# A change to a kernel

A Trainium2 kernel in Tile for eight cores. Each change is traced through the code before it is run; then its result is given, and at the end why.

## The reference

~~~python
import jax, jax.numpy as jnp
from jax import lax
import numpy as np
D_MODEL = 2048
BATCH = 1
SEQ = 512
DEPTH = 1
CHUNK = 64
D_MIX = D_MODEL
D_CONV = D_MIX // 2
CONV_GROUPS = 8
CONV_WIDTH = 3
D_GLA_V = D_MIX - D_CONV
GLA_HEADS = 4
GLA_DV = D_GLA_V // GLA_HEADS
GLA_DK = GLA_DV // 2
D_GLA_K = GLA_HEADS * GLA_DK
GATE_RANK = 16
GATE_NORMALIZER = 16.0
D_FF = 4 * D_MODEL
EPS = 1e-6
IN_SIZES = (D_CONV, D_CONV, D_CONV, D_GLA_K, D_GLA_K, D_GLA_V, D_GLA_V, GATE_RANK)
D_IN = sum(IN_SIZES)
kernel_name = "hymba_conv_gla_sqrelu_block"
def rmsnorm(x, g):
    xf = x.astype(jnp.float32)
    y = xf * lax.rsqrt(jnp.mean(xf * xf, axis=-1, keepdims=True) + EPS)
    return (y * g.astype(jnp.float32)).astype(x.dtype)
def group_rms(x, groups):
    xf = x.astype(jnp.float32).reshape(x.shape[:-1] + (groups, x.shape[-1] // groups))
    xf = xf * lax.rsqrt(jnp.mean(xf * xf, axis=-1, keepdims=True) + EPS)
    return xf.reshape(x.shape)
def short_conv_mixer(b_gate, c_gate, h, conv_w, conv_g):
    seq = h.shape[1]
    u = c_gate * h
    up = jnp.pad(u, ((0, 0), (CONV_WIDTH - 1, 0), (0, 0)))
    conv = sum(up[:, k:k + seq, :] * conv_w[:, k] for k in range(CONV_WIDTH))
    y = b_gate * conv
    return (group_rms(y, CONV_GROUPS) * conv_g.astype(jnp.float32)).astype(h.dtype)
def gla_chunk_causal(q, k, v, log_a):
    bsz, seq, nh, dk = q.shape
    dv = v.shape[-1]
    nc = seq // CHUNK
    f32 = jnp.float32
    q = q.astype(f32).reshape(bsz, nc, CHUNK, nh, dk) * (dk ** -0.5)
    k = k.astype(f32).reshape(bsz, nc, CHUNK, nh, dk)
    v = v.astype(f32).reshape(bsz, nc, CHUNK, nh, dv)
    la = log_a.astype(f32).reshape(bsz, nc, CHUNK, nh, dk)
    b_cum = jnp.cumsum(la, axis=2)
    b_end = b_cum[:, :, -1:]
    k_dec = k * jnp.exp(b_end - b_cum)
    kv = jnp.einsum('bnshk,bnshv->bnhkv', k_dec, v)
    decay = jnp.exp(b_end[:, :, 0])
    def step(state, xs):
        q_c, dec_c, kv_c = xs
        state = dec_c[..., None] * state + kv_c
        o_c = jnp.einsum('bthk,bhkv->bthv', q_c, state)
        return state, o_c
    s0 = jnp.zeros((bsz, nh, dk, dv), f32)
    xs = (jnp.moveaxis(q, 1, 0), jnp.moveaxis(decay, 1, 0), jnp.moveaxis(kv, 1, 0))
    _, o = lax.scan(step, s0, xs)
    return jnp.moveaxis(o, 0, 1).reshape(bsz, seq, nh, dv)
def setup_float32(seed: int = 0) -> dict:
    key = jax.random.key(0)
    ks = jax.random.split(key, 14)
    f32 = jnp.float32
    nrm = lambda k, shape, s: jax.random.normal(k, shape, f32) * s
    gain = lambda k, shape: 1.0 + 0.02 * jax.random.normal(k, shape, f32)
    return {
        "x": jax.random.normal(ks[0], (BATCH, SEQ, D_MODEL), f32),
        "norm1_g": gain(ks[1], (DEPTH, D_MODEL)),
        "w_in": nrm(ks[2], (DEPTH, D_MODEL, D_IN), D_MODEL ** -0.5),
        "w_gate_up": nrm(ks[3], (DEPTH, GATE_RANK, D_GLA_K), GATE_RANK ** -0.5),
        "b_gate": nrm(ks[4], (DEPTH, D_GLA_K), 0.1),
        "conv_w": nrm(ks[5], (DEPTH, D_CONV, CONV_WIDTH), CONV_WIDTH ** -0.5),
        "conv_norm_g": gain(ks[6], (DEPTH, D_CONV)),
        "gla_norm_g": gain(ks[7], (DEPTH, GLA_DV)),
        "w_out": nrm(ks[8], (DEPTH, D_MIX, D_MODEL), D_MIX ** -0.5),
        "norm2_g": gain(ks[9], (DEPTH, D_MODEL)),
        "w_ff1": nrm(ks[10], (DEPTH, D_MODEL, D_FF), D_MODEL ** -0.5),
        "w_ff2": nrm(ks[11], (DEPTH, D_FF, D_MODEL), D_FF ** -0.5),
        "norm_f_g": gain(ks[12], (D_MODEL,)),
    }
def reference_float32(x, norm1_g, w_in, w_gate_up, b_gate, conv_w, conv_norm_g, gla_norm_g,
              w_out, norm2_g, w_ff1, w_ff2, norm_f_g):
    bsz, seq, _ = x.shape
    split_at = [int(i) for i in np.cumsum(IN_SIZES)[:-1]]
    for l in range(DEPTH):
        u = rmsnorm(x, norm1_g[l])
        z = u @ w_in[l]
        cb, cc, ch, q, k, v, og, a_low = jnp.split(z, split_at, axis=-1)
        y_conv = short_conv_mixer(cb, cc, ch, conv_w[l], conv_norm_g[l])
        log_a = jax.nn.log_sigmoid(a_low @ w_gate_up[l] + b_gate[l]) / GATE_NORMALIZER
        o = gla_chunk_causal(q.reshape(bsz, seq, GLA_HEADS, GLA_DK),
                             k.reshape(bsz, seq, GLA_HEADS, GLA_DK),
                             v.reshape(bsz, seq, GLA_HEADS, GLA_DV),
                             log_a.reshape(bsz, seq, GLA_HEADS, GLA_DK))
        o = o * lax.rsqrt(jnp.mean(o * o, axis=-1, keepdims=True) + EPS)
        o = o * gla_norm_g[l].astype(jnp.float32) * jax.nn.silu(
            og.astype(jnp.float32).reshape(bsz, seq, GLA_HEADS, GLA_DV))
        y_gla = o.reshape(bsz, seq, D_GLA_V).astype(x.dtype)
        y = jnp.concatenate([y_conv, y_gla], axis=-1)
        x = x + y @ w_out[l]
        h = rmsnorm(x, norm2_g[l])
        x = x + jnp.square(jax.nn.relu(h @ w_ff1[l])) @ w_ff2[l]
    return rmsnorm(x, norm_f_g)
_drawn_inputs = setup_float32
def setup_float32(seed=0):
    import zlib
    import numpy as np
    out = dict(_drawn_inputs(seed))
    spreads = {}
    factors = {'b_gate': 3.608,
     'conv_norm_g': 4.672,
     'gla_norm_g': 7.89,
     'norm2_g': 3.511,
     'norm_f_g': 2.913}
    for name, (base, spread) in spreads.items():
        noise = np.random.default_rng([zlib.crc32(name.encode()), seed]).standard_normal(out[name].shape)
        drawn = base * np.exp(spread * noise) if base else spread * noise
        out[name] = __import__('jax').numpy.asarray(drawn.astype(out[name].dtype))
    for name, factor in factors.items():
        out[name] = (out[name] * factor).astype(out[name].dtype)
    return out
def setup_inputs():
    return {k: jnp.asarray(v).astype(jnp.bfloat16) for k, v in setup_float32(0).items()}
def reference(**inputs):
    out = reference_float32(**{k: v.astype(jnp.float32) for k, v in inputs.items()})
    return jax.tree.map(lambda v: v.astype(jnp.bfloat16), out)
~~~

## The kernel

This version passes the check below. Lines that stand in the diff are not repeated here, as marked.

~~~python
import math
from concourse import mybir
import concourse.bass as bass
C8 = ("core_a", "core_b", "hbm")
C4 = ("core_b", "hbm")
BF = mybir.dt.bfloat16
F32 = mybir.dt.float32
ACT = mybir.ActivationFunctionType
OP = mybir.AluOpType
EPS = 1e-6
def input_shard_spec():
    return {
        "w_gate_up": (None, None, C4),
        "b_gate": (None, C4),
        "conv_w": (None, C4, None),
        "conv_norm_g": (None, C4),
# ... lines 17 to 23 stand in the diff
    out = outs[0]
    groups = [list(range(8))]
    x = ins["x"][0]
    w_in = ins["w_in"][0].rearrange("(k p) n -> p k n", p=128)
    pid = nc.sync.partition_id()
    pid_v = nc.vector.partition_id()
    with tc.sbuf_pool(name="sb", bufs=1) as sb, tc.sbuf_pool(name="wk", bufs=2) as wk, tc.tile_pool(
        name="ps", bufs=1, space=bass.MemoryType.PSUM
    ) as pp:
        def bank(tag, bufs, dt=F32, n=512):
            return pp.tile([128, n], dt, name=tag, tag=tag, bufs=bufs)
# ... lines 35 to 41 stand in the diff
        w_a = sb.tile([128, 16, 32], BF, name="w_a")
        vec = sb.tile([22, 128], BF, name="vec")
# ... lines 44 to 56 stand in the diff
        hi = pid // 4
        nc.gpsimd.memset(w_a[:], 0.0)
        nc.gpsimd.memset(wg[:], 0.0)
        ldx(0)
        ldx(1)
        nc.sync.dma_start(out=vec[0:16, :], in_=ins["norm1_g"][0].rearrange("(k p) -> k p", p=128))
        nc.sync.dma_start(out=vec[16:18, :], in_=ins["norm2_g"][0].rearrange("(k p) -> k p", p=128))
        nc.sync.dma_start(out=vec[18:20, :], in_=ins["conv_norm_g"][0].rearrange("(k p) -> k p", p=128))
        nc.sync.dma_start(out=vec[20:22, :], in_=ins["gla_norm_g"][0].rearrange("(k p) -> k p", p=128))
        ldw(w_v, 4096 - hi * 3072 + (pid % 4) * 256, 256)
        ldw(w_qk[:, 1], 3584 - hi * 1408 + (pid % 4) * (hi * 128 + 128), 128)
        nc.sync.dma_start(out=w_a[:, :, 0:16], in_=w_in[:, :, 6144:6160])
        ldx(2)
        ldx(3)
        for j in range(4):
            nc.sync.dma_start(out=wg[32 * j : 32 * j + 16, :], in_=ins["w_gate_up"][0])
        nc.sync.dma_start(out=bg[:], in_=ins["b_gate"][:, :])
        nc.sync.dma_start(out=cw_b[:], in_=ins["conv_w"][0].rearrange("(m p) k -> p m k", p=128))
        ldw(w_qk[:, 0], 3072 - hi * 1024 + (pid % 4) * (hi * 128 + 128), 128)
        ldw(w_og, 5120 - hi * 5120 + (pid % 4) * 256, 256)
        wo_v = ins["w_out"][0].rearrange("(k p) n -> p k n", p=128)
        bulk = []
        def ldb(out, in_):
            d = nc.sync.dma_start(out=out, in_=in_)
            if len(bulk) >= 2:
                after(d, bulk[-2])
            bulk.append(d)
            return d
        def after(d, e):
            tc.add_manual_dep(
                d.ins,
                e.ins.name,
# ... lines 89 to 119 stand in the diff
        ones_b = sb.tile([1, 128], BF, name="ones_b")
        g = nc.gpsimd
        def fill_where_zero(t, pattern, base, cm, fill, n):
            g.affine_select(
                out=t, in_=t, pattern=pattern, base=base, channel_multiplier=cm, compare_op=OP.not_equal, fill=fill
            )
        g.memset(identz[:], 0.0)
        fill_where_zero(ident[:], [[-1, 128]], 0, 1, 1.0, 128)
        g.memset(epst[:], EPS)
        g.memset(ones_m[:], 1.0 / 128)
        g.memset(tri[:], 1.0 / 16)
        g.affine_select(
            out=tri[:], in_=tri[:], pattern=[[-1, 128]], base=0, channel_multiplier=1, compare_op=OP.is_gt, fill=0.0
        )
        g.memset(tri[64:128, 0:64], 0.0)
        g.memset(blk[:], 0.0)
        g.memset(blk[0:64, 0:1], 1.0 / 16)
        g.memset(blk[64:128, 1:2], 1.0 / 16)
# ... lines 138 to 158 stand in the diff
        nc.vector.memset(wz[:], 0.0)
        wps = bank("sm", 4)
        for _ in range(22):
            nc.tensor.matmul(wps[:, 0:256], wz[:, 0:128], wz[:], start=True, stop=True)
        wout = sb.tile([128, 1], F32, name="wout")
        nc.vector.tensor_copy(out=wout[:], in_=wps[:, 0:1])
        vps = bank("sm", 4, BF, 1024)
        nc.tensor.transpose(vps[:, 0:22], vec[:, :], ident[0:22, 0:22])
        nc.vector.tensor_copy(out=cols[:], in_=vps[:, 0:22])
        g1c = cols[:, 0:16]
        def rs(dst, src, scale, bias=0.0):
# ... lines 170 to 178 stand in the diff
            nc.vector.scalar_tensor_tensor(
                out=junk[:, 1088:],
                in0=xs[i][:, 1088:],
                scalar=1.0,
                in1=xs[i][:, 1088:],
                op0=OP.mult,
                op1=OP.mult,
                accum_out=sb_[:],
            )
            nc.vector.tensor_tensor(out=ss[:], in0=ss[:], in1=sb_[:], op=OP.add)
            r = wk.tile([128, 1], F32, name="rstd")
            rs(r[:], ss[:], 1.0 / 2048)
# ... lines 191 to 208 stand in the diff
                            dst[:, j, :], ps[:, j * 128 : j * 128 + 128], ACT.Identity, scale=g1c[:, k : k + 1]
                        )
                else:
                    nc.vector.tensor_tensor(
                        out=dst,
                        in0=ps[:].rearrange("p (j t) -> p j t", j=4),
# ... lines 215 to 232 stand in the diff
        wo2 = [w_og[:, :, 0:128], w_og[:, :, 128:256]]
        qk_s = [sb.tile([128, 2, 256], BF, name=f"qk_s{h}") for h in range(2)]
        v_s = [sb.tile([128, 2, 256], BF, name=f"v_s{h}") for h in range(2)]
        ys = [sb.tile([128, 2, 512], BF, name=f"ys{h}") for h in range(2)]
# ... lines 237 to 254 stand in the diff
                    nc.tensor.matmul(
                        aps[32 * j : 32 * j + 32, :], w_a[:, 4 * j + k, :], uT[h][:, 4 * j + k, :], start=k == 0, stop=k == 3
# ... lines 257 to 262 stand in the diff
                nc.tensor.matmul(gt, aT[:, t * 128 : t * 128 + 128], wg[:], start=True, stop=False)
                nc.tensor.matmul(gt, ones_b[:], bg[:], start=False, stop=True)
            la = t256("la")
            tmp = t256("tmp")
            nc.scalar.activation(tmp[:], G, ACT.Abs)
# ... lines 268 to 273 stand in the diff
                nc.tensor.matmul(
                    D[:, 256 + 2 * t : 258 + 2 * t], la[:, t * 128 : t * 128 + 128], blk[:], start=True, stop=True
# ... lines 276 to 296 stand in the diff
                nc.tensor.matmul(
                    kvp[c % 2][:, c // 2 * 256 : c // 2 * 256 + 256],
                    kd[r0 : r0 + 64, c // 2, :],
                    vt[r0 : r0 + 64, c // 2, :],
# ... lines 301 to 306 stand in the diff
                if n == 0:
                    nc.vector.tensor_copy(out=S[:, 0, :], in_=src)
                else:
                    nc.vector.scalar_tensor_tensor(
                        out=S[:, n, :],
                        in0=S[:, n - 1, :],
                        scalar=ex[:, 256 + c : 257 + c],
                        in1=src,
# ... lines 315 to 404 stand in the diff
                replica_groups=groups, shared_outs=[dst], sems=1, stream=f"s{next(seq)}"
            ) as cc:
                (recv,) = cc.sems
                inc = cc.remote_dma_broadcast_einops(dst, src, remote_sem=recv, repeat=pattern)
                cc.wait_inc(recv, inc, acquire=[dst])
        def alltoall(dst, src, pattern, sizes=None):
            with tc.collective(
                replica_groups=groups, shared_outs=[dst], sems=1, stream=f"s{next(seq)}"
            ) as cc:
                (recv,) = cc.sems
                inc = cc.remote_dma_broadcast_einops(dst, src, remote_sem=recv, rearrange=pattern, sizes=sizes)
                cc.wait_inc(recv, inc, acquire=[dst])
# ... lines 417 to 424 stand in the diff
        def p2(h):
            ps = bank("mm", 4)
            for m in range(2):
                pm = ps[:, m * 256 : m * 256 + 256]
                for c in range(2):
                    for r in range(8):
                        nc.tensor.matmul(
                            pm,
                            w_o[:, (r + 4) % 8 * 2 + c, m * 128 : m * 128 + 128],
                            yall[h][:, r, c, :],
                            start=c + r == 0,
                            stop=False,
                        )
                for t in range(2):
                    nc.tensor.matmul(
                        pm,
                        x_own[:, 2 * h + t, m * 128 : m * 128 + 128],
                        identz[:, 128 - 128 * t : 384 - 128 * t],
                        start=False,
                        stop=t == 1,
                    )
# ... lines 446 to 462 stand in the diff
                f = 2 * fp + j
                for k in range(16):
                    nc.tensor.matmul(
                        ps[:, j * 256 : j * 256 + 256],
                        w1[fp][:, k, j * 128 : j * 128 + 128],
                        xall[h][:, k // 2, k % 2, :],
                        start=k == 0,
                        stop=k == 15,
                    )
# ... lines 472 to 593 stand in the diff
~~~

## The check

Each version is built for the chip and then run in the instruction-level simulator with its race detector on. The run must end, and the outputs must be finite and agree with the reference within bounds. A version can fail by a data race, a semaphore race, a deadlock, NaN or inf, wrong values, a read of memory that it has not written, or a refusal by the build. The simulator fills memory that was never written with NaN and refuses most reads of bytes that still belong to an earlier tile. Tile gives a tile its slot at its first write; tiles of one tag take their slots in the order in which the code first writes them, while other ready work may be reordered; a deadlock over slots is found when the kernel is built.

## Change 1, to the kernel above

~~~diff
--- before.py
+++ after.py
@@ -17,7 +17,8 @@
         "w_out": (None, None, C8),
         "norm2_g": (None, C8),
         "w_ff1": (None, None, C8),
-        "w_ff2": (None, C8, None),
+        "w_ff2": (None, None, C8),
+        "norm_f_g": (C8,),
     }
 def kernel(tc, ins, outs):
     nc = tc.nc
@@ -35,7 +36,8 @@
         nc.scalar.preload_act_table_set("natural_log_exp_and_others")
         def share(tag, shape, name, dt=BF):
             return sb.tile(shape, dt, name=name, tag=tag)
-        xs = [share(f"x_part{i}", [128, 2048], f"x{i}") for i in range(4)]
+        xs2 = [share(f"x_{i}", [128, 2, 2048], f"x{i}") for i in range(2)]
+        xs = [xs2[i // 2][:, i % 2, :] for i in range(4)]
         w_qk = share("w2_0", [128, 2, 16, 128], "w_qk")
         w_v = share("w2_1", [128, 16, 256], "w_v")
         w_og = share("w2_2", [128, 16, 256], "w_og")
@@ -44,13 +46,13 @@
         cw_b = sb.tile([128, 2, 3], BF, name="cw_b")
         wg = sb.tile([128, 128], BF, name="wg")
         bg = sb.tile([1, 128], BF, name="bg")
-        gf_b = sb.tile([128, 512], BF, name="gf_b")
+        gf_b = sb.tile([128, 256], BF, name="gf_b")
         x_own = sb.tile([128, 4, 256], BF, name="x_own")
         w_o = sb.tile([128, 16, 256], BF, name="w_o")
-        w1 = [sb.tile([128, 16, 256], BF, name=f"w1_{i}") for i in range(4)]
+        w1 = [share(f"w1_{i}", [128, 16, 256], f"w1_{i}") for i in range(4)]
         w2 = []
         def ldx(i):
-            nc.sync.dma_start(out=xs[i][:], in_=x[i * 128 : (i + 1) * 128, :])
+            nc.sync.dma_start(out=xs[i], in_=x[i * 128 : (i + 1) * 128, :])
         def ldw(dst, off, n):
             for s in (0, 8):
                 nc.sync.dma_start(out=dst[:, s : s + 8, :], in_=w_in[:, s : s + 8, bass.ds(off, n)])
@@ -89,31 +91,30 @@
                 mybir.DependencyInfo(mybir.DependencyClass.Sync, mybir.DependencyReason.DATA),
                 reason="pace",
             )
-        for s in range(0, 16, 8):
-            ldb(w_o[:, s : s + 8, :], wo_v[:, s : s + 8, :])
-        ldb(x_own[:], x.rearrange("(a p) n -> p a n", p=128)[:, :, bass.ds(pid * 256, 256)])
+        def ldb4(dst, src):
+            for s in range(0, 16, 4):
+                ldb(dst[:, s : s + 4, :], src[:, s : s + 4, :])
+        ldb4(w_o, wo_v)
+        xo_v = x.rearrange("(a p) n -> p a n", p=128)
+        for t in (0, 2):
+            ldb(x_own[:, t : t + 2, :], xo_v[:, t : t + 2, bass.ds(pid * 256, 256)])
         w1_v = ins["w_ff1"][0].rearrange("(k p) n -> p k n", p=128)
         for i in range(4):
-            for s in range(0, 16, 8):
-                ldb(w1[i][:, s : s + 8, :], w1_v[:, s : s + 8, i * 256 : (i + 1) * 256])
-        gfv = ins["norm_f_g"].rearrange("(j c) -> j c", j=4)
-        for j in range(4):
-            nc.sync.dma_start(out=gf_b[32 * j : 32 * j + 32, :], in_=gfv[j : j + 1, :].broadcast_to([32, 512]))
-        w2_v = ins["w_ff2"][0].rearrange("(k p) n -> p k n", p=128)
+            ldb4(w1[i], w1_v[:, :, i * 256 : (i + 1) * 256])
+        nc.sync.dma_start(out=gf_b[:], in_=ins["norm_f_g"][:].unsqueeze(0).broadcast_to([128, 256]))
+        w2_v = ins["w_ff2"][0].rearrange("(r f j p) n -> f j p r n", r=8, f=4, j=2)
         def load_w2(gate):
-            for i in range(4):
-                w2.append(share(f"w2_{i}", [128, 8, 512], f"w2_{i}"))
-                for s in range(0, 8, 4):
-                    d = ldb(w2[i][:, s : s + 4, :], w2_v[:, s : s + 4, i * 512 : (i + 1) * 512])
-                    if i + s == 0:
+            for f in range(4):
+                w2.append(share(f"w2_{f}", [128, 2, 8, 256], f"w2_{f}"))
+                for j in range(2):
+                    d = ldb(w2[f][:, j], w2_v[f, j])
+                    if f + j == 0:
                         after(d, gate)
         identz = sb.tile([128, 384], BF, name="identz")
         ident = identz[:, 128:256]
         ones_m = sb.tile([128, 128], BF, name="ones_m")
         tri = sb.tile([128, 128], F32, name="tri")
         blk = sb.tile([128, 2], F32, name="blk")
-        bsum = sb.tile([128, 128], F32, name="bsum")
-        sel = [sb.tile([128, 32], BF, name=f"sel{t}") for t in range(2)]
         epst = sb.tile([128, 1], F32, name="epst")
         U = sb.tile([128, 2, 514], F32, name="U")
         lns = sb.tile([128, 1], F32, name="lns")
@@ -138,21 +139,6 @@
         g.memset(U[:, :, 0:2], 0.0)
         g.memset(lns[:], -0.5 * math.log(128.0))
         g.memset(ones_b[:], 1.0)
-        g.memset(bsum[:], 0.0)
-        for d in range(-3, 4):
-            fill_where_zero(bsum[:], [[-1, 128]], 32 * d, 1, 1.0 / 2048, 128)
-        for t in range(2):
-            g.memset(sel[t][:], 0.0)
-            for r in range(8):
-                g.affine_select(
-                    out=sel[t][:, 16 * t : 16 * t + 16],
-                    in_=sel[t][:, 16 * t : 16 * t + 16],
-                    pattern=[[-1, 16]],
-                    base=-16 * r,
-                    channel_multiplier=1,
-                    compare_op=OP.not_equal,
-                    fill=1.0,
-                )
         cols = sb.tile([128, 22], F32, name="cols")
         cw = sb.tile([128, 2, 3], F32, name="cw")
         wz = sb.tile([128, 256], BF, name="wz")
@@ -170,9 +156,9 @@
             n = src.shape[0]
             nc.scalar.activation(dst, src, ACT.Ln, bias=epst[0:n, :], scale=scale)
             nc.scalar.activation(dst, dst, ACT.Exp, scale=-0.5, bias=bias)
-        uT = [share(f"uT_prec{h}", [128, 16, 256], f"uT{h}") for h in range(2)]
+        uT = [share(f"uT_{h}", [128, 16, 256], f"uT{h}") for h in range(2)]
         def stats(i):
-            junk = wk.tile([128, 2048], BF, name="junk", bufs=1)
+            junk = wk.tile([128, 2048], BF, name="junk", tag="junk", bufs=2)
             ss = wk.tile([128, 1], F32, name="ss")
             sb_ = wk.tile([128, 1], F32, name="ssb")
             nc.scalar.activation(junk[:, 0:1088], xs[i][:, 0:1088], ACT.Square, accum_out=ss[:])
@@ -191,18 +177,17 @@
             dg = wk.tile([128, 128], BF, name="diag", bufs=4)
             nc.vector.tensor_scalar(out=dg[:], in0=ident[:], scalar1=r[:], scalar2=None, op0=OP.mult)
             return dg
-        def transp(i):
+        def transp(i, dg, tags, act):
             h, t = i // 2, i % 2
-            dg = stats(i)
             for kq in range(4):
-                ps = bank("mm", 4)
+                ps = bank(tags[kq % len(tags)], 4)
                 for j in range(4):
                     k = 4 * kq + j
                     nc.tensor.matmul(
                         ps[:, j * 128 : j * 128 + 128], xs[i][:, k * 128 : (k + 1) * 128], dg[:], start=True, stop=True
                     )
                 dst = uT[h][:, 4 * kq : 4 * kq + 4, t * 128 : t * 128 + 128]
-                if kq == 1:
+                if kq in act:
                     for j in range(4):
                         k = 4 * kq + j
                         nc.scalar.activation(
@@ -215,18 +200,17 @@
                         in1=g1c[:, 4 * kq : 4 * kq + 4].unsqueeze(2).broadcast_to([128, 4, 128]),
                         op=OP.mult,
                     )
-        def pairblock(h, ws):
-            ps = bank("mm", 4)
-            for m in range(2):
-                for k in range(16):
-                    nc.tensor.matmul(
-                        ps[:, m * 256 : m * 256 + 256], ws[m][:, k, :], uT[h][:, k, :], start=k == 0, stop=k == 15
-                    )
+        def colblock(h, w, mid=None):
+            ps = bank("mm", 4)[:, 0:256]
+            for k in range(16):
+                if k == 8 and mid:
+                    mid()
+                nc.tensor.matmul(ps, w[:, k, :], uT[h][:, k, :], start=k == 0, stop=k == 15)
             return ps
         def t256(name):
-            return wk.tile([128, 256], F32, name=name, tag="t256", bufs=5)
+            return wk.tile([128, 256], F32, name=name, tag="t256", bufs=12)
         def t512(name):
-            return wk.tile([128, 2, 256], F32, name=name, tag="t512", bufs=6)
+            return wk.tile([128, 2, 256], F32, name=name, tag="t512", bufs=2)
         def two(ap):
             return ap.rearrange("p (m t) -> p m t", m=2)
         wv2 = [w_v[:, :, 0:128], w_v[:, :, 128:256]]
@@ -237,18 +221,17 @@
         S = share("S_X1", [128, 8, 256], "S", F32)
         Sb = {}
         hi_v = pid_v // 4
-        def do_v(h):
-            ps = pairblock(h, wv2)
-            nc.scalar.copy(v_s[h][:], two(ps[:]))
-        def do_qk(h, m):
-            ps = bank("mm", 4)[:, 0:256]
-            for k in range(16):
-                nc.tensor.matmul(ps, w_qk[:, m, k, :], uT[h][:, k, :], start=k == 0, stop=k == 15)
+        def do_v(h, m, mid=None):
+            ps = colblock(h, wv2[m], mid)
+            nc.scalar.copy(v_s[h][:, m, :], ps)
+        def do_qk(h, m, mid=None):
+            ps = colblock(h, w_qk[:, m], mid)
             if m == 0:
                 nc.scalar.copy(qk_s[h][:, m, :], ps)
             else:
                 nc.vector.tensor_copy(out=qk_s[h][:, m, :], in_=ps)
-        def do_gla1(h):
+        st = [{}, {}]
+        def gla_a(h):
             aps = bank("sm", 4)[:, 0:256]
             for j in range(4):
                 for k in range(4):
@@ -257,6 +240,9 @@
                     )
             aT = wk.tile([128, 256], BF, name="aT")
             nc.vector.tensor_copy(out=aT[:], in_=aps)
+            st[h]["aT"] = aT
+        def gla_g(h):
+            aT = st[h]["aT"]
             G = bank("sm", 4)[:, 0:256]
             for t in range(2):
                 gt = G[:, t * 128 : t * 128 + 128]
@@ -268,6 +254,22 @@
             nc.scalar.activation(tmp[:], tmp[:], ACT.Exp, scale=-1.0)
             nc.scalar.activation(tmp[:], tmp[:], ACT.Ln, bias=1.0)
             nc.vector.scalar_tensor_tensor(out=la[:], in0=G, scalar=0.0, in1=tmp[:], op0=OP.min, op1=OP.subtract)
+            st[h]["la"] = la
+        def gla_t(h):
+            tp = bank("sm", 4, BF, 1024)
+            for t in range(2):
+                sl = slice(t * 128, t * 128 + 128)
+                nc.tensor.transpose(tp[:, 384 * t : 384 * t + 128], qk_s[h][:, 1, sl], ident)
+                for m in range(2):
+                    nc.tensor.transpose(
+                        tp[:, 384 * t + 128 * (m + 1) : 384 * t + 128 * (m + 2)], v_s[h][:, m, sl], ident
+                    )
+            tp3 = tp[:, 0:768].rearrange("p (t c) -> p t c", t=2)
+            vt = wk.tile([128, 2, 256], BF, name="vt")
+            nc.scalar.copy(vt[:], tp3[:, :, 128:384])
+            st[h].update(vt=vt, tp3=tp3)
+        def gla_d(h):
+            la, tp3 = st[h]["la"], st[h]["tp3"]
             D = bank("sm", 4)
             nc.tensor.matmul(D[:, 0:256], tri[:], la[:], start=True, stop=True)
             for t in range(2):
@@ -276,21 +278,13 @@
                 )
             ex = wk.tile([128, 260], F32, name="ex")
             nc.scalar.activation(ex[:], D[:, 0:260], ACT.Exp)
-            tp = bank("sm", 4, BF, 1024)
-            for t in range(2):
-                sl = slice(t * 128, t * 128 + 128)
-                nc.tensor.transpose(tp[:, 384 * t : 384 * t + 128], qk_s[h][:, 1, sl], ident)
-                for m in range(2):
-                    nc.tensor.transpose(
-                        tp[:, 384 * t + 128 * (m + 1) : 384 * t + 128 * (m + 2)], v_s[h][:, m, sl], ident
-                    )
-            tp3 = tp[:, 0:768].rearrange("p (t c) -> p t c", t=2)
-            vt = wk.tile([128, 2, 256], BF, name="vt")
-            nc.scalar.copy(vt[:], tp3[:, :, 128:384])
             kd = wk.tile([128, 2, 128], BF, name="kd")
             nc.vector.tensor_tensor(
                 out=kd[:], in0=tp3[:, :, 0:128], in1=ex[:, 0:256].rearrange("p (t c) -> p t c", t=2), op=OP.mult
             )
+            st[h].update(ex=ex, kd=kd)
+        def gla_s(h):
+            kd, vt, ex = st[h]["kd"], st[h]["vt"], st[h]["ex"]
             kvp = [bank("sm", 4), bank("sm", 4)]
             for c in range(4):
                 r0 = c % 2 * 64
@@ -301,6 +295,7 @@
                     start=True,
                     stop=True,
                 )
+            Sb = wk.tile([128, 4, 256], BF, name=f"Sb{h}", tag="Sb")
             for c in range(4):
                 n = 4 * h + c
                 src = kvp[c % 2][:, c // 2 * 256 : c // 2 * 256 + 256]
@@ -315,90 +310,95 @@
                         op0=OP.mult,
                         op1=OP.add,
                     )
-            Sb[h] = wk.tile([128, 4, 256], BF, name=f"Sb{h}", tag="Sb")
-            nc.scalar.copy(Sb[h][:], S[:, 4 * h : 4 * h + 4, :])
-        oR = {}
-        cvs = {}
-        def do_conv(h):
-            if h == 0:
+                if c % 2:
+                    nc.scalar.copy(Sb[:, c - 1 : c + 1, :], S[:, n - 1 : n + 1, :])
+            st[h]["Sb"] = Sb
+        def do_conv(h, m):
+            if h + 1 == m + 0 and m == 1:
                 nc.vector.tensor_copy(out=cw[:], in_=cw_b[:])
             o = 256 * h
-            nc.vector.tensor_tensor(out=U[:, :, 2 + o : 258 + o], in0=qk_s[h][:], in1=v_s[h][:], op=OP.mult)
-            cv = t512(f"cv{h}")
-            cvs[h] = cv
-            for m in range(2):
-                nc.vector.tensor_scalar(
-                    out=cv[:, m, :], in0=U[:, m, o + 2 : o + 258], scalar1=cw[:, m, 2:3], scalar2=None, op0=OP.mult
+            eng = nc.vector
+            eng.tensor_tensor(out=U[:, m, 2 + o : 258 + o], in0=qk_s[h][:, m, :], in1=v_s[h][:, m, :], op=OP.mult)
+            cv = t256(f"cv{h}{m}")
+            st[h][f"cv{m}"] = cv
+            eng.tensor_scalar(
+                out=cv[:], in0=U[:, m, o + 2 : o + 258], scalar1=cw[:, m, 2:3], scalar2=None, op0=OP.mult
+            )
+            for j in (1, 0):
+                eng.scalar_tensor_tensor(
+                    out=cv[:],
+                    in0=U[:, m, o + j : o + j + 256],
+                    scalar=cw[:, m, j : j + 1],
+                    in1=cv[:],
+                    op0=OP.mult,
+                    op1=OP.add,
                 )
-                for j in (1, 0):
-                    nc.vector.scalar_tensor_tensor(
-                        out=cv[:, m, :],
-                        in0=U[:, m, o + j : o + j + 256],
-                        scalar=cw[:, m, j : j + 1],
-                        in1=cv[:, m, :],
-                        op0=OP.mult,
-                        op1=OP.add,
-                    )
-        def do_gla2(h):
+        def gla_o(h):
             op = bank("sm", 4)
-            for m in range(2):
-                for c in range(4):
+            for c in range(4):
+                for m in range(2):
                     nc.tensor.matmul(
                         op[:, m * 256 + c * 64 : m * 256 + c * 64 + 64],
-                        Sb[h][:, c, m * 128 : m * 128 + 128],
+                        st[h]["Sb"][:, c, m * 128 : m * 128 + 128],
                         qk_s[h][:, 0, c * 64 : c * 64 + 64],
                         start=True,
                         stop=True,
                     )
             sq = wk.tile([128, 2, 256], BF, name="osq", tag="sq")
             nc.scalar.activation(sq[:], two(op[:]), ACT.Square)
+            st[h].update(op=op, osq=sq)
+        def gla_n(h):
+            op, sq = st[h]["op"], st[h]["osq"]
             sp = bank("sm", 4)[:, 0:256]
             for m in range(2):
                 nc.tensor.matmul(sp, ones_m[:], sq[:, m, :], start=m == 0, stop=m == 1)
             ro = t256("ro")
             rs(ro[:], sp, 0.5 / 128.0, bias=lns[:])
-            oR[h] = t512(f"oR{h}")
             for m in range(2):
+                oR = t256(f"oR{h}{m}")
                 nc.vector.scalar_tensor_tensor(
-                    out=oR[h][:, m, :],
+                    out=oR[:],
                     in0=op[:, m * 256 : m * 256 + 256],
                     scalar=cols[:, 20 + m : 21 + m],
                     in1=ro[:],
                     op0=OP.mult,
                     op1=OP.mult,
                 )
-        def do_og(h):
-            ps = pairblock(h, wo2)
-            p3 = two(ps[:])
-            cv = cvs[h]
-            m_ = t512("og_m")
-            nc.vector.tensor_scalar(out=m_[:], in0=p3, scalar1=-40.0, scalar2=None, op0=OP.max)
+                st[h][f"oR{m}"] = oR
+        def do_og(h, m, mid=None):
+            ps = colblock(h, wo2[m], mid)
+            cv = st[h][f"cv{m}"]
+            m_ = t256("og_m")
+            nc.vector.tensor_scalar(out=m_[:], in0=ps, scalar1=-80.0, scalar2=None, op0=OP.max)
+            nc.vector.tensor_tensor(out=cv[:], in0=cv[:], in1=ps, op=OP.mult)
+            sq = wk.tile([128, 256], BF, name="csq", tag="csq")
+            nc.scalar.activation(sq[:], cv[:], ACT.Square)
             nc.scalar.activation(m_[:], m_[:], ACT.Exp, scale=-1.0)
-            nc.vector.tensor_tensor(out=cv[:], in0=cv[:], in1=p3, op=OP.mult)
-            sq = wk.tile([128, 2, 256], BF, name="csq", tag="sq")
-            nc.scalar.activation(sq[:], cv[:], ACT.Square)
-            ms = bank("sm", 4)
-            nc.tensor.matmul(ms[:], ones_m[:], sq[:].rearrange("p m t -> p (m t)"), start=True, stop=True)
+            st[h][f"og{m}"] = ps, m_, sq
+        def og_ms(h, m):
+            ps, m_, sq = st[h][f"og{m}"]
+            cv, oR = st[h][f"cv{m}"], st[h][f"oR{m}"]
+            ms = bank("sm", 4)[:, 0:256]
+            nc.tensor.matmul(ms, ones_m[:], sq[:], start=True, stop=True)
+            rc = t256("rc")
+            rs(rc[:], ms, 1.0)
             nc.scalar.activation(m_[:], m_[:], ACT.Ln, bias=1.0)
             nc.scalar.activation(m_[:], m_[:], ACT.Exp, scale=-1.0)
-            rc = t512("rc")
-            rs(rc[:], two(ms[:]), 1.0)
-            nc.vector.tensor_tensor(out=oR[h][:], in0=oR[h][:], in1=p3, op=OP.mult)
+            nc.vector.tensor_tensor(out=oR[:], in0=oR[:], in1=ps, op=OP.mult)
+            nc.vector.scalar_tensor_tensor(
+                out=ys[h][:, bass.ds(1 - hi_v, 1), m * 256 : m * 256 + 256].rearrange("p o t -> p (o t)"),
+                in0=cv[:],
+                scalar=cols[:, 18 + m : 19 + m],
+                in1=rc[:],
+                op0=OP.mult,
+                op1=OP.mult,
+            )
             nc.vector.tensor_tensor(
-                out=ys[h][:, bass.ds(hi_v, 1), :].rearrange("p o (m t) -> p (o m) t", m=2),
-                in0=oR[h][:],
+                out=ys[h][:, bass.ds(hi_v, 1), m * 256 : m * 256 + 256].rearrange("p o t -> p (o t)"),
+                in0=oR[:],
                 in1=m_[:],
                 op=OP.mult,
             )
-            for m in range(2):
-                nc.vector.scalar_tensor_tensor(
-                    out=ys[h][:, bass.ds(1 - hi_v, 1), m * 256 : m * 256 + 256],
-                    in0=cv[:, m : m + 1, :],
-                    scalar=cols[:, 18 + m : 19 + m],
-                    in1=rc[:, m : m + 1, :],
-                    op0=OP.mult,
-                    op1=OP.mult,
-                )
         seq = iter(range(100))
         def allgather(dst, src, pattern):
             with tc.collective(
@@ -417,8 +417,11 @@
         yall = {}
         xall = {}
         x1g = [sb.tile([128, 2, 256], BF, name=f"x1g{h}") for h in range(2)]
-        x1r = [sb.tile([128, 8, 64], BF, name=f"x1r{h}") for h in range(2)]
-        xres = [sb.tile([128, 8, 64], BF, name=f"xres{h}") for h in range(2)]
+        x1r = [sb.tile([128, 2, 256], BF, name=f"x1r{h}") for h in range(2)]
+        ss1 = [sb.tile([128, 2], F32, name=f"ss1_{h}") for h in range(2)]
+        ss8 = [sb.tile([128, 8, 2], F32, name=f"ss8_{h}") for h in range(2)]
+        r2 = [sb.tile([128, 2], F32, name=f"r2_{h}") for h in range(2)]
+        X1 = share("S_X1", [128, 4, 256], "X1", F32)
         def e1(h):
             yall[h] = share(f"gat{h}", [128, 8, 2, 256], f"yall{h}")
             allgather(yall[h][:].rearrange("p r c f -> p r (c f)"), ys[h][:, 0, :], "R p f -> S p R f")
@@ -446,17 +449,33 @@
             for m in range(2):
                 pm = ps[:, m * 256 : m * 256 + 256]
                 nc.scalar.activation(x1g[h][:, m, :], pm, ACT.Identity, scale=cols[:, 16 + m : 17 + m])
-            for m in range(2):
-                pm = ps[:, m * 256 : m * 256 + 256]
-                nc.vector.tensor_copy(
-                    out=x1r[h][:].rearrange("p s (m t u) -> p m t s u", m=2, t=2)[:, m],
-                    in_=pm.rearrange("p (t s u) -> p t s u", t=2, s=8),
-                )
+            nc.vector.tensor_copy(out=x1r[h][:], in_=two(ps[:]))
         def e2(h):
             xall[h] = share(f"gat{2 - 2 * h}", [128, 8, 2, 256], f"xall{h}")
             allgather(xall[h][:], x1g[h][:], "R p c f -> S p R c f")
-            alltoall(xres[h][:], x1r[h][:], "R p S f -> S p R f")
+        def resid(h):
+            tp = bank("sm", 4, BF, 1024)
+            for t in range(2):
+                for m in range(2):
+                    nc.tensor.transpose(
+                        tp[:, 256 * t + 128 * m : 256 * t + 128 * m + 128], x1r[h][:, m, t * 128 : t * 128 + 128], ident
+                    )
+            X = X1[:, 2 * h : 2 * h + 2, :]
+            nc.vector.tensor_copy(out=X, in_=tp[:, 0:512].rearrange("p (t c) -> p t c", t=2))
+            for t in range(2):
+                junk = wk.tile([128, 256], BF, name="junk2", tag="csq")
+                nc.scalar.activation(junk[:], X[:, t, :], ACT.Square, accum_out=ss1[h][:, t : t + 1])
+            allgather(ss8[h][:], ss1[h][:], "R p c -> S p R c")
+            nc.vector.tensor_reduce(
+                out=r2[h][:], in_=ss8[h][:].rearrange("p r t -> p t r"), axis=mybir.AxisListType.X, op=OP.add
+            )
+            nc.vector.tensor_scalar(
+                out=r2[h][:], in0=r2[h][:], scalar1=1.0 / 2048, scalar2=EPS, op0=OP.mult, op1=OP.add
+            )
+            nc.vector.reciprocal(out=r2[h][:], in_=r2[h][:])
         aT2 = [sb.tile([128, 8, 256], BF, name=f"aT2_{h}") for h in range(2)]
+        aall = [[], []]
+        atags = [["uT_0", "uT_1", "x_0", "x_1"], ["w1_0", "w1_1", "w1_2", "w1_3"]]
         def p3(h, fp):
             ps = bank("mm", 4)
             for j in range(2):
@@ -472,122 +491,101 @@
             rl = t512("rl")
             nc.scalar.activation(rl[:], two(ps[:]), ACT.Relu)
             e = nc.vector.tensor_tensor(out=aT2[h][:, 2 * fp : 2 * fp + 2, :], in0=rl[:], in1=rl[:], op=OP.mult)
+            al = share(atags[h][fp], [128, 8, 2, 256], f"aall{h}{fp}")
+            aall[h].append(al)
+            allgather(al[:], aT2[h][:, 2 * fp : 2 * fp + 2, :], "R p c f -> S p R c f")
             return e
-        prec = {}
+        ftags = ["gat1", "gat2", "gat0", "gat1"]
         def p4(i):
             h, t = i // 2, i % 2
-            part = share(f"x_part{i}", [128, 2048], f"part{i}")
-            if t == 0:
-                prec[h] = share(f"uT_prec{h}", [128, 2, 2048], f"prec{h}")
-            for j in range(4):
-                ps = bank("mm", 4)
-                for f in range(8):
-                    nc.tensor.matmul(
-                        ps[:], aT2[h][:, f, t * 128 : t * 128 + 128], w2[j][:, f, :], start=f == 0, stop=f == 7
-                    )
-                dst = part[:, j * 512 : j * 512 + 512]
-                if j % 2 == 0:
-                    nc.vector.tensor_copy(out=dst, in_=ps[:])
-                else:
-                    nc.scalar.copy(dst, ps[:])
-            alltoall(prec[h][:, t, :], part[:], "R (S t) c -> S (R t) c", sizes={"t": 16, "S": 8})
-        X1b = share("S_X1", [128, 2, 512], "X1", F32)
-        X1 = [X1b[:, h, :] for h in range(2)]
-        r2 = [sb.tile([128, 1], F32, name=f"r2_{h}") for h in range(2)]
-        fin = [sb.tile([128, 512], BF, name=f"fin{h}") for h in range(2)]
-        def rowsum(dst_ps, src):
-            junk = wk.tile([128, 512], BF, name="junk2", tag="sq")
-            s = wk.tile([128, 1], F32, name="s1")
-            nc.scalar.activation(junk[:], src, ACT.Square, accum_out=s[:])
-            nc.tensor.matmul(dst_ps, bsum[:], s[:], start=True, stop=True)
-        def resid(h):
-            ps = bank("sm", 4)
-            for r in range(8):
-                for m in range(2):
-                    cb = 2 * r + m
-                    j = cb // 4
-                    nc.tensor.matmul(
-                        ps[32 * j : 32 * j + 32, cb % 4 * 128 : cb % 4 * 128 + 128],
-                        xres[h][:, r, 32 * m : 32 * m + 32],
-                        ident[:],
-                        start=True,
-                        stop=True,
-                    )
-            nc.vector.tensor_copy(out=X1[h], in_=ps[:])
-            q = bank("sm", 4)[:, 0:1]
-            rowsum(q, X1[h])
-            nc.vector.tensor_scalar(out=r2[h][:], in0=q, scalar1=EPS, scalar2=None, op0=OP.add)
-            nc.vector.reciprocal(out=r2[h][:], in_=r2[h][:])
-        def final(h):
-            F = bank("sm", 4)
-            for j in range(4):
-                for t in range(2):
-                    nc.tensor.matmul(
-                        F[32 * j : 32 * j + 32, :],
-                        sel[t][:],
-                        prec[h][:, t, j * 512 : j * 512 + 512],
-                        start=t == 0,
-                        stop=t == 1,
-                    )
-            x2 = wk.tile([128, 512], F32, name="x2", tag="t512", bufs=6)
+            ps = bank("mm", 4)[:, 0:256]
+            for fp in range(4):
+                for j in range(2):
+                    for r in range(8):
+                        nc.tensor.matmul(
+                            ps,
+                            aall[h][fp][:, r, j, t * 128 : t * 128 + 128],
+                            w2[fp][:, j, r, :],
+                            start=fp + j + r == 0,
+                            stop=fp == 3 and j == 1 and r == 7,
+                        )
+            x2 = t256("x2")
             nc.vector.scalar_tensor_tensor(
-                out=x2[:], in0=F[:], scalar=r2[h][:], in1=X1[h], op0=OP.mult, op1=OP.add
-            )
-            q = bank("sm", 4)[:, 0:1]
-            rowsum(q, x2[:])
+                out=x2[:], in0=ps, scalar=r2[h][:, t : t + 1], in1=X1[:, i, :], op0=OP.mult, op1=OP.add
+            )
+            fin = wk.tile([128, 258], BF, name="fin", bufs=2)
+            junk = wk.tile([128, 256], BF, name="junk2", tag="csq")
+            nc.scalar.activation(junk[:], x2[:], ACT.Square, accum_out=fin[:, 256:258].bitcast(F32))
+            nc.vector.tensor_tensor(out=fin[:, 0:256], in0=x2[:], in1=gf_b[:], op=OP.mult)
+            fall = share(ftags[i], [128, 8, 258], f"fall{i}")
+            allgather(fall[:], fin[:], "R p c -> S p R c")
+            tot = wk.tile([128, 1], F32, name="tot")
+            nc.vector.tensor_reduce(
+                out=tot[:], in_=fall[:, :, 256:258].bitcast(F32), axis=mybir.AxisListType.XY, op=OP.add
+            )
             rf = wk.tile([128, 1], F32, name="rf")
-            rs(rf[:], q, 1.0)
-            nc.vector.scalar_tensor_tensor(
-                out=fin[h][:], in0=x2[:], scalar=rf[:], in1=gf_b[:], op0=OP.mult, op1=OP.mult
-            )
-            fall = share(f"gat{2 - h}", [128, 8, 512], f"fall{h}")
-            allgather(fall[:], fin[h][:], "R p c -> S p R c")
-            for j in range(4):
-                for t in range(2):
-                    p0 = 32 * j + 16 * t
-                    eng = nc.sync if t == 0 else nc.scalar
-                    eng.dma_start(
-                        out=out[0, h * 256 + t * 128 : h * 256 + t * 128 + 128, j * 512 : j * 512 + 512].rearrange(
-                            "(r u) c -> u r c", r=8
-                        ),
-                        in_=fall[p0 : p0 + 16, :, :],
-                    )
-        transp(0)
-        transp(1)
-        do_v(0)
-        do_qk(0, 1)
-        do_gla1(0)
-        do_qk(0, 0)
-        do_conv(0)
-        do_gla2(0)
-        do_og(0)
-        e1(0)
-        transp(2)
-        transp(3)
-        do_v(1)
-        do_qk(1, 1)
-        do_gla1(1)
-        do_qk(1, 0)
-        do_conv(1)
-        do_gla2(1)
-        p2(0)
-        e2(0)
-        do_og(1)
-        e1(1)
-        gate = p3(0, 0)
-        p3(0, 1)
-        p2(1)
-        e2(1)
-        load_w2(gate)
-        p3(0, 2)
-        p3(0, 3)
-        resid(0)
-        for f in range(4):
-            p3(1, f)
-        resid(1)
-        p4(0)
-        p4(1)
-        final(0)
-        p4(2)
-        p4(3)
-        final(1)
+            rs(rf[:], tot[:], 1.0 / 2048)
+            fo = wk.tile([128, 8, 256], BF, name="fo", tag="junk", bufs=2)
+            nc.vector.tensor_scalar(
+                out=fo[:, 0:4, :], in0=fall[:, 0:4, 0:256], scalar1=rf[:], scalar2=None, op0=OP.mult
+            )
+            nc.vector.tensor_scalar(
+                out=fo[:, 4:5, :], in0=fall[:, 4:5, 0:256], scalar1=rf[:], scalar2=None, op0=OP.mult
+            )
+            nc.scalar.activation(fo[:, 5:8, :], fall[:, 5:8, 0:256], ACT.Identity, scale=rf[:])
+            for c in range(2):
+                nc.sync.dma_start(
+                    out=out[0, i * 128 : i * 128 + 128, c * 1024 : c * 1024 + 1024],
+                    in_=fo[:, 4 * c : 4 * c + 4, :].rearrange("p r c -> p (r c)"),
+                )
+        with tc.manual_schedule(engines={mybir.EngineType.PE}):
+            d0 = stats(0)
+            transp(0, d0, ["mm"], (1,))
+            d1 = stats(1)
+            transp(1, d1, ["sm"], (1, 3))
+            do_v(0, 0)
+            do_v(0, 1)
+            do_qk(0, 1)
+            gla_a(0)
+            d2 = stats(2)
+            transp(2, d2, ["mm"], (1,))
+            gla_g(0)
+            gla_t(0)
+            do_conv(0, 1)
+            d3 = stats(3)
+            transp(3, d3, ["mm"], (1,))
+            do_qk(0, 0, lambda: gla_d(0))
+            do_og(0, 1, lambda: gla_s(0))
+            do_conv(0, 0)
+            do_og(0, 0, lambda: gla_o(0))
+            do_v(1, 0, lambda: (gla_n(0), og_ms(0, 1)))
+            do_v(1, 1, lambda: og_ms(0, 0))
+            e1(0)
+            do_qk(1, 1)
+            gla_a(1)
+            do_conv(1, 1)
+            do_qk(1, 0, lambda: gla_g(1))
+            do_conv(1, 0)
+            gla_t(1)
+            p2(0)
+            e2(0)
+            gla_d(1)
+            do_og(1, 0, lambda: gla_s(1))
+            do_og(1, 1, lambda: gla_o(1))
+            gla_n(1)
+            og_ms(1, 0)
+            og_ms(1, 1)
+            e1(1)
+            resid(0)
+            p3(0, 0)
+            gate = p3(0, 1)
+            load_w2(gate)
+            p2(1)
+            e2(1)
+            p3(0, 2)
+            resid(1)
+            p3(0, 3)
+            for f in range(4):
+                p3(1, f)
+            for i in range(4):
+                p4(i)
~~~

### Trace

1. Hunks in order.
   - Specs: `w_ff2` is sharded over columns, `norm_f_g` by `C8`.
   - `xs2` is two tiles `[128,2,2048]`, tags `x_0`, `x_1`; `xs` are views.
   - `gf_b` is 256 wide; `w1` gets tags `w1_i`; loads are cut into fours; `w2_v` is laid out as f, j, p, r, n.
   - `bsum`, `sel` and their fills go.
   - `uT` tags become `uT_h`; `junk` bufs 2; `transp` takes a diagonal, bank tags and ACT quarters.
   - `pairblock` becomes `colblock` with `mid`; `t256` bufs 12, `t512` bufs 2.
   - GLA splits into `gla_a/g/t/d/s/o/n`; conv and og go per `m`; the clamp is -80.
   - `resid` transposes `x1r` and gathers `ss1` into `ss8`.
   - `p3` gathers squares into `aall`; `p4` contracts all of D_FF, gathers `fin` into `fall`, writes `out`.
   - The main sequence runs under `manual_schedule` for PE.

2. Sharding of the second feed-forward product. `w_ff1` gives each core 1024 columns; `p3` covers them as 256·fp + 128·j + p. `aall` dim `R` is the sending core, so the global row is 1024·r + 256·f + 128·j + p. `"(r f j p) n -> f j p r n"` with r=8, f=4, j=2, p=128 gives exactly that. `ldb(w2[f][:, j], w2_v[f, j])` moves `[128,8,256]` to `[128,8,256]`. First trip of `p4(0)`: `aall[0][0][:,0,0,0:128]` with `w2[0][:,0,0,:]`; middle trip fp=2, j=0, r=3: row base 3·1024+512 on both sides; last fp=3, j=1, r=7: 7·1024+896 on both sides. `start` is true only when fp+j+r is 0, `stop` only at the last. Values are right.

3. Residual and norms. `p2` leaves columns on partitions and tokens in free. The transposes put token t·128+p on partitions and column 128m+c at `256*t+128*m`. `X1[:, 2h:2h+2, :]` therefore agrees with `X1[:, i, :]`. `ss1` is a sum over the core's 256 columns; summing `ss8` over `r` gives 2048 columns; `r2` is 1/(mean+EPS), the squared scale that relu squared needs. In `p4` the `ACT.Square` sum is taken from `x2` before the gain, while `fin` holds `x2*gf_b`. The gathered sums over 8 cores scaled by 1/2048 go through `rs`. `gf_b` holds this core's 256 gains. Output column R·256+c matches `fo`, whose halves are 4·256 = 1024. Correct, with one more bf16 rounding.

4. The bitcast columns. `fin` row is 516 bytes, `256:258` begins at byte 512, a multiple of 4. In `fall` rows step 258 bf16 = 129 fp32, so the view `[128,8,1]` is aligned. The accumulator goes to fp32 and both reductions are fp32, so no low-precision accumulation is visible. The Trainium skill (SBUF) asks only for element alignment, which holds.

5. Slot reuse in `sb`, each with one slot per tag. Is a tile overwritten while still needed?
   - `aall00` on `uT_0`: last reader of `uT[0]` is `do_og(0,0)`. `aall01` on `uT_1`: last reader is `do_og(1,1)`, written before `p3(0,0)`.
   - `aall02`, `aall03` on `x_0`, `x_1`: readers are `transp(0..3)` and `stats`, all earlier.
   - `aall1f` on `w1_f`: `p3(1,f)` reads `w1[f]`, then its result is gathered into that slot; `w1[f+1]` is another tag.
   - `gat0`: yall0, xall1, fall2; `gat1`: yall1, fall0, fall3; `gat2`: xall0, fall1. Each earlier tile has its last read (`p2`, `p3`, `fo`) before the next write in code.
   - `S_X1`: S is last read in `gla_s(1)`, before `resid(0)`. `X1` was created early, but its slot is taken at first write, so creation does not block S.
   - `w2_0..w2_2`: the loads come after `do_og(1,1)`.
   All are 8192 bytes or less in slots of 8192. Remote writers reach these slots through `shared_outs=[dst]` and the local readers through `acquire=[dst]`.

6. Can the fixed PE order deadlock on `mm`? `do_og(0,1)` and `do_og(0,0)` hold two banks until `og_ms`. `do_v(1,0)` opens a third and runs `gla_n(0)` and `og_ms(0,1)` inside; `do_v(1,1)` takes the fourth and runs `og_ms(0,0)`. `do_qk(1,1)` then needs a bank; the first og bank is released by the DVE multiply `oR*ps`, whose inputs come from PE work already issued. In the second half `do_og(1,0)` and `do_og(1,1)` hold two, freed by `og_ms` before `p3(0,0)`. No wait points forward.

7. The `sm` tag. `tp` stays from `gla_t` to `kd` in `gla_d`; then D; then two `kvp`: at most four with D already reducible by `ex`. For h=0 nothing allocates between `gla_t` and D. `op` plus `sp` plus `ms` is three. For h=1, `tp` waits over `p2(0)`, which uses `mm` only. `resid(0)` comes after `og_ms(1,1)`. Closed with four banks.

8. `t256`, in write order: la, tmp, cv01, m01, cv00, m00, ro, oR00, oR01, rc, rc, cv11: twelve. The thirteenth, la of h=1, can take la of h=0, long finished; the fifteenth, cv10, can take cv01, finished in `og_ms(0,1)`, which precedes it on PE. m10, m11, ro, oR10 likewise follow finished tiles. `csq` with two: 01, 00, then 10 and 11 after `og_ms(0,*)`; `junk2` after those. `t512` serves only `rl`. No cycle.

9. Are new names written before use? `do_conv(0,1)` follows `do_qk(0,1)` and `do_v(0,1)`, and copies `cw` since h+1==m==1; it is the first conv. `do_conv(0,0)` follows `do_qk(0,0)`. `og_ms(0,1)` reads `oR1` after `gla_n(0)` in the same lambda. `gla_s` reads `kd`, `vt`, `ex` from `gla_d`, `gla_t`. `Sb` chunks are copied at c=1 (states 0,1) and c=3 (states 2,3), filling all four. U columns before h=1 come from h=0, and 0:2 from the memset.

10. Interleaved accumulation. A `mid` issues `start=True` matmuls between k=7 and k=8. The Trainium skill (PSUM) says such a start clears bits over its own bank only; `colblock` has its own `mm` tile and the mids use `sm` tiles, so the partial sum survives. In `gla_s` the two row halves go to separate `kvp` banks.

11. The clamp -80: exp(80) is about 5.5e34, finite in fp32, and og values are near unit normal, so neither -40 nor -80 is reached. `ys` slots: the two dynamic halves are written by one engine and their order does not matter to content; `e1` sends half 0 after both `og_ms` calls.

12. Space: `t256` +7 KiB, `t512` -8, `junk` +4, `csq` about +1, `fin` about -1, `xres` -2, constants about -1. The total is near level. Eighteen collectives replace twelve, each with one semaphore; the limit the builder sets is unseen.

13. Weighing. No step ends in a fault. The riskiest new access is the gather of `aall1f` into `w1_f`, closed by `w1[fp]` being read only in `p3(0,fp)` and `p3(1,fp)`, both ahead in the code of that gather, which names the slot in `shared_outs`. Unseen builder limits on small remote copies of 8 bytes remain the residual doubt. The forecast is a pass.

Verdict before the run: it passes the check (chance of passing: 82 in 100).

### Result

The version produced NaN or inf.

~~~text
concourse.bass_interp.WorkerFailure: Worker process crashed during simulation: 4 (exit code 1), 7 (exit code 1), 8 (exit code 1)
Worker 4 raised bass_rust.NonfiniteError: fin_1509 has 1 nan elements, 0.0030281007751937986%
(The other workers' errors are in this exception's `raised`, and on stderr.)
~~~

## Trying a fix

`fin` is bf16 `[128, 258]`, 33024 elements, and 1/33024 is the printed 0.0030281...%: one bf16 element is NaN. Values of `x2*gf_b` in columns 0 to 255 would hardly give a lone NaN. The line `accum_out=fin[:, 256:258].bitcast(F32)`, which the change adds, stores a finite fp32 sum as two bf16 slots. Its low 16 mantissa bits are arbitrary; read as bf16 they are NaN when bits 7 to 14 are all one and the last seven are not all zero, about one sum in 258. `allgather(fall[:], fin[:], ...)` likely reads them as bf16, which step 4 left out. The repair must put real bf16 numbers in both slots and keep the sum's precision: the rounded sum and its remainder. This keeps one gather. The bitcast in `tot`'s reduction is the matching slip; `ss1` and `ss8` are F32 throughout.

~~~diff
--- before.py
+++ after.py
@@ -516,5 +516,8 @@
             fin = wk.tile([128, 258], BF, name="fin", bufs=2)
             junk = wk.tile([128, 256], BF, name="junk2", tag="csq")
-            nc.scalar.activation(junk[:], x2[:], ACT.Square, accum_out=fin[:, 256:258].bitcast(F32))
+            s2 = wk.tile([128, 1], F32, name="s2")
+            nc.scalar.activation(junk[:], x2[:], ACT.Square, accum_out=s2[:])
+            nc.vector.tensor_copy(out=fin[:, 256:257], in_=s2[:])
+            nc.vector.tensor_tensor(out=fin[:, 257:258], in0=s2[:], in1=fin[:, 256:257], op=OP.subtract)
             nc.vector.tensor_tensor(out=fin[:, 0:256], in0=x2[:], in1=gf_b[:], op=OP.mult)
             fall = share(ftags[i], [128, 8, 258], f"fall{i}")
@@ -522,5 +525,5 @@
             tot = wk.tile([128, 1], F32, name="tot")
             nc.vector.tensor_reduce(
-                out=tot[:], in_=fall[:, :, 256:258].bitcast(F32), axis=mybir.AxisListType.XY, op=OP.add
+                out=tot[:], in_=fall[:, :, 256:258], axis=mybir.AxisListType.XY, op=OP.add
             )
             rf = wk.tile([128, 1], F32, name="rf")
~~~

Both slots now hold finite bf16 numbers whose sum is the fp32 sum to about 2^-17. The reduction over `XY` adds all sixteen into fp32 `tot`, so `rf` is practically unchanged. Shapes, collectives and gather sizes stay; `s2` adds a few bytes in `wk`. The run had already reached `fin`, so most of the kernel was sound, but the last gathers and stores on reused `gat` slots may hide a second fault. Chance of passing: 88 in 100.

The patched version passed the check.

The run bears out that finite bf16 numbers in both slots are enough. It does not show that they are the only repair: an F32 tile of its own for the sum, gathered as `ss1` is into `ss8`, would avoid the bf16 view too. Which access to `fin` raised the error stays open, so the try's "likely" is a guess about code not shown. The patched version was not run on a chip. The patch removes the non-finite bf16 elements, but it serves only the check: by the code, the bitcast version moves the same sums intact, so the patch mends no wrong value in the output. It gives up exact fp32 transport of the sum and adds two vector instructions per `p4`.

## Why change 1 failed

The message and the passing run fit one reading: the simulator judged the 33024 elements of `fin` as bf16, the tile's own dtype, although two columns had been written as F32. Whether it judges so at every access, or only at one made as bf16 such as the gather of `fin[:]`, the printed lines do not show. Before the change the row sums lived in separate F32 tiles such as `s1`, and `fin` held only bf16 results.

On a chip only the checker objects: the Trainium skill (DMA) gives the default operation as a memcpy, and the only later reader of those bytes restores F32.

The trace in hindsight. Step 4 went wrong. It took up the bitcast columns and asked only whether the address was aligned and whether the accumulation was fp32. Both held. It assumed that a word valid as F32 is harmless in a BF tile, and never read the two halves as bf16.

The four `fin` tiles on eight cores hold 4096 sums. With a low half that is NaN or inf about once in 256, some 16 are to be expected, so a hit was close to certain.

Step 13 therefore said wrongly that no step ends in a fault and ranked the wrong access as riskiest, and its leftover doubt about small remote copies was unrelated. Step 8 lists `la` before `tmp` in its write order, but `gla_g` writes `tmp` first; this slip is harmless. Recounted, its twelve `t256` slots and the eighteen collectives of step 12 stand.

To carry over. When a change packs fp32 words into a bf16 tile through `bitcast`, read each half as bf16 too: under this simulator's non-finite check, arbitrary low mantissa bits read as NaN or inf about once in 256 words.
